# A change to a kernel

A Trainium2 kernel in raw Bass. Each change is traced through the code before it is run; then its result is given, and at the end why.

## The inputs

From the reference program:

~~~python
D_MODEL = 2048
BATCH = 1
SEQ = 128
DEPTH = 2
DEC_BATCH = 1
DEC_SEQ = 256
PAST_LEN = 128
GRID_W = 64
N_MIXERS = 2
N_NA_LAYERS = (DEPTH + 1) // 2
N_DN_LAYERS = DEPTH // 2
EPS = 1e-6
Q_BLOCK = 128
NA_HEADS = 16
NA_HEAD_DIM = D_MODEL // NA_HEADS
NA_WIDTH = NA_HEADS * NA_HEAD_DIM
NA_IN = 4 * NA_WIDTH
WIN_R = 8
WIN_C = 16
DN_K_HEADS = 16
DN_V_HEADS = 32
DN_HEAD_DIM = 128
DN_KEY_WIDTH = DN_K_HEADS * DN_HEAD_DIM
DN_VAL_WIDTH = DN_V_HEADS * DN_HEAD_DIM
DN_CONV_WIDTH = 2 * DN_KEY_WIDTH + DN_VAL_WIDTH
DN_IN = DN_CONV_WIDTH + DN_VAL_WIDTH + 4 * DN_V_HEADS
DN_CONV = 5
DN_CHUNK = 64
kernel_name = "hybrid_natten_deltanet_diffusion_step"
_drawn_inputs = setup_inputs
def setup_inputs(seed: int = 0) -> dict:
    key = jax.random.key(seed)
    ks = jax.random.split(key, 24)
    f32 = jnp.float32
    def nrm(k, shape, s=1.0):
        return jax.random.normal(k, shape, f32) * s
    dt = jnp.exp(jax.random.uniform(ks[19], (N_DN_LAYERS, 2, DN_V_HEADS), f32,
                                    jnp.log(1e-3), jnp.log(1e-1)))
    return {
        "x_prompt": nrm(ks[0], (BATCH, SEQ, D_MODEL)),
        "x_sample": nrm(ks[1], (DEC_BATCH, DEC_SEQ, D_MODEL)),
        "cache_na_k": nrm(ks[2], (DEC_BATCH, N_NA_LAYERS, PAST_LEN, NA_HEADS, NA_HEAD_DIM)),
        "cache_na_v": nrm(ks[3], (DEC_BATCH, N_NA_LAYERS, PAST_LEN, NA_HEADS, NA_HEAD_DIM)),
        "state_dn": nrm(ks[4], (DEC_BATCH, N_DN_LAYERS, 2, DN_V_HEADS, DN_HEAD_DIM, DN_HEAD_DIM), 0.1),
        "c": nrm(ks[5], (DEC_BATCH, D_MODEL)),
        "c_ctx": nrm(ks[6], (D_MODEL,)),
        "norm_w": 1.0 + nrm(ks[7], (DEPTH, D_MODEL), 0.02),
        "ada_w": nrm(ks[8], (DEPTH, D_MODEL, 3 * D_MODEL), 0.5 * D_MODEL ** -0.5),
        "ada_b": nrm(ks[9], (DEPTH, 3 * D_MODEL), 0.02),
        "na_w_in": nrm(ks[10], (N_NA_LAYERS, D_MODEL, NA_IN), D_MODEL ** -0.5),
        "na_w_out": nrm(ks[11], (N_NA_LAYERS, NA_WIDTH, D_MODEL), NA_WIDTH ** -0.5),
        "na_rpb": nrm(ks[12], (N_NA_LAYERS, NA_HEADS, 2 * WIN_R - 1, 2 * WIN_C - 1), 0.1),
        "dn_w_in": nrm(ks[13], (N_DN_LAYERS, D_MODEL, DN_IN), D_MODEL ** -0.5),
        "dn_conv_w": nrm(ks[14], (N_DN_LAYERS, DN_CONV, DN_CONV_WIDTH), DN_CONV ** -0.5),
        "dn_a_log": jnp.log(jax.random.uniform(ks[15], (N_DN_LAYERS, 2, DN_V_HEADS), f32, 1.0, 16.0)),
        "dn_dt_bias": jnp.log(jnp.expm1(dt)),
        "dn_norm_w": 1.0 + nrm(ks[16], (N_DN_LAYERS, DN_HEAD_DIM), 0.02),
        "dn_w_out": nrm(ks[17], (N_DN_LAYERS, DN_VAL_WIDTH, D_MODEL), DN_VAL_WIDTH ** -0.5),
        "final_norm_w": 1.0 + nrm(ks[18], (D_MODEL,), 0.02),
    }
def setup_inputs(seed=0):
    import zlib
    import numpy as np
    out = dict(_drawn_inputs(seed))
    spreads = {}
    factors = {'cache_na_k': 3.45,
     'cache_na_v': 2.822,
     'na_rpb': 64.0,
     'dn_norm_w': 27.072,
     'final_norm_w': 7.833}
    for name, (base, spread) in spreads.items():
        noise = np.random.default_rng([zlib.crc32(name.encode()), seed]).standard_normal(out[name].shape)
        drawn = base * np.exp(spread * noise) if base else spread * noise
        out[name] = __import__('jax').numpy.asarray(drawn.astype(out[name].dtype))
    for name, factor in factors.items():
        out[name] = (out[name] * factor).astype(out[name].dtype)
    return out
~~~

## The kernel

This version passes the check below. Parts that the changes do not touch are left out, as marked.

~~~python
from contextlib import ExitStack
import concourse.bass as bass
import numpy as np
from concourse import mybir
F32 = mybir.dt.float32
F32R = mybir.dt.float32r
ACT = mybir.ActivationFunctionType
ALU = mybir.AluOpType
AX_X = mybir.AxisListType.X
P = 128
D_MODEL = 2048
KT = D_MODEL // P
CTX = 128
LAT = 256
T = CTX + LAT
CHUNKS = T // P
# ... lines 17 to 20 left out
DN_K_HEADS = 16
# ... lines 22 to 31 left out
CONV_OUT = PADDED - 2 * PAD
# ... lines 33 to 39 left out
CONSTS = ["ident", "ones", "le", "ge", "gt", "lt", "near", "grid"]
def shape_constants():
# ... lines 42 to 46 left out
    tables = {"ident": m == i, "ones": m >= 0, "le": m <= i, "ge": m >= i, "gt": m > i, "lt": m < i,
              "near": m // 16 == i // 16, "grid": grid}
# ... lines 49 to 74 left out
    for n, item in enumerate(items):
        want = (n + 1) * len(parts) // (len(items) + 1)
        plan += parts[used:want] + [item]
        used = want
    return plan + parts[used:]
def with_ada(halves):
    plan = []
    for k in halves:
        plan += plan_fill([], [k]) + [("ada", k)]
    return plan
NA_PLAN = (with_ada([0, 1, 2, 3, 4]) + [("scores",)] + with_ada([5, 6]) + [("values",)] + plan_fill([], [7])
           + [("turn_probs",), ("ada", 7), ("attend",)])
NEWTON = 3
INVERT = [["ct"], ["p2", "p2t"], ["p4", "p4t", "x1"], ["p8t", "x2"], ["x3"], ["xt0"]]
for _n in range(1, NEWTON + 1):
    INVERT += [[f"t{_n}"], [f"xn{_n}", f"xt{_n}"]]
INVERT += [["res"], ["xf"]]
READ_BY_SCALAR = {"p2", "p2t", "p4", "p4t", "p8t", "xt0"} | {f"x{a}{n}" for a in "nt" for n in range(1, NEWTON + 1)}
_last = [("invert", n) for n in range(5, len(INVERT) - 1)] + [("recall", "A"), ("invert", len(INVERT) - 1)]
_scan = [("apply", "0"), ("apply", "A"), ("state", "A"), ("state", "0"), ("recall", "B"), ("apply", "B"), ("out",)]
DN_PLAN = (plan_fill([("decay", 0), ("decay", 1), ("broad", 1), ("decay", 2), ("broad", 2)], [0, 1])
           + plan_fill([], [2, 3, 4]) + [("norms",)] + plan_fill([], [5]) + [("gram",)]
# ... lines 97 to 102 stand in the diff
        what, arg = item[0], item[1] if len(item) > 1 else None
        if what == "decay":
            made.append((f"decay{arg}", "act"))
        elif what == "broad":
            made.append((f"broad{arg}", "act"))
        elif what == "norms":
            made += [("ss0", "act"), ("ss1", "act")]
        elif what == "gram":
            made += [(f"gram{c}", "dve") for c in range(CHUNKS)]
        elif what == "values":
            made.append((f"values{arg}", "dve"))
        elif what == "invert":
            for c in range(CHUNKS):
                made += [(f"{p}_{c}", "act" if p in READ_BY_SCALAR else "dve") for p in INVERT[arg]]
        elif what in ("recall", "apply"):
            made.append((f"{what}{arg}", "act" if what == "apply" and arg == "B" else "dve"))
        elif what == "state":
            made.append((f"state{arg}", "act" if arg == "0" else "dve"))
        elif what == "out_norm":
            made += [("on0", "act"), ("on1", "act")]
    return made
PRODUCTS = dn_products()
PRODUCT_AT = {name: n for n, (name, _) in enumerate(PRODUCTS)}
RING, RING_AT = 4, 2
assert len(PRODUCTS) % RING == 0
SCAN = {"0": (0, 0), "A": (1, 2), "B": (2, 1)}
def emit(nc, known, dram):
    steps = Steps(known)
    done = steps.done
    with ExitStack() as ctx:
# ... lines 133 to 136 left out
        banks = [ctx.enter_context(nc.psum_tensor(f"bank{n}", [P, 512], F32)) for n in range(8)]
# ... lines 138 to 144 left out
        K = {n: consts[:, j, :] for j, n in enumerate(CONSTS)}
# ... lines 146 to 155 left out
        TAB = [P, CHUNKS, 2, DN_V_HEADS]
# ... lines 157 to 159 left out
        bg = sb("bg", [P, CHUNKS, P])
        beta_now = sb("beta_now", [P, CHUNKS, 2, 2])
        g_now = sb("g_now", [P, CHUNKS, 2, 2])
# ... lines 163 to 188 left out
        V = region.take("V", [P, CHUNKS, P])
        gate_na = region.take("gate_na", [P, T])
        cache_k1 = region.take("cache_k1", [P, P])
# ... lines 192 to 194 left out
        probsT = region.take("probsT", [P, CTX + CHUNKS * LAT])
# ... lines 196 to 199 left out
        for c in range(CHUNKS):
            for name in ("mtr", "d", "e", "f", "g", "x"):
                inv[name, c] = region.take(f"inv_{name}{c}", [P, 4, P], F32R)
        overlay = Region(f32r_at - scratch_at)
        vn = {s: overlay.take(f"v_new{s}", [P, 4, P]) for s in "0AB"}
        vs = {s: overlay.take(f"v_state{s}", [P, 4, P]) for s in "0A"}
# ... lines 206 to 213 left out
        for c in range(CHUNKS):
            for name in ("c", "mt"):
                inv[name, c] = region.take(f"inv_{name}{c}", [P, 4, P])
        R = {"A": inv["mt", 1], "B": inv["mt", 2]}
# ... lines 218 to 220 left out
        dn_v = region.take("dn_v", [P, CHUNKS, 2, P])
        k_nat = region.take("k_nat", [P, CHUNKS, P])
        gram = region.take("gram", [P, 2, 2, P])
        decay = [region.take(f"decay{c}", [P, 4, P]) for c in range(CHUNKS)]
        q_dec = [None] + [region.take(f"q_dec{c}", [P, 4, P]) for c in (1, 2)]
        S = region.take("S", [P, 4, P])
# ... lines 227 to 248 left out
        def raw_wait(eng, phase, turn, k):
            n, _, per, _, _, _ = pos[phase]
            eng.wait_ge(raw_full[(n + k) % RAW_SLOTS], 16 * ((n + k) // RAW_SLOTS + 1) + turn * (16 * per // RAW_SLOTS))
            return (n + k) % RAW_SLOTS
        def split_place(phase, turn, k):
            n, m, per, split, _, _ = pos[phase]
# ... lines 255 to 259 left out
        def split_hi(act, phase, turn, k):
            raw_n, mk = split_place(phase, turn, k)
            _, _, per, split, _, _ = pos[phase]
# ... lines 263 to 274 left out
        def multiply(pe, phase, turn, k, part, hi, lo):
            raw_n, mk = split_place(phase, turn, k)
            _, m, per, split, t, tiles = pos[phase]
            tile, half = k // 2, k % 2
            bank = banks[(t + tile) % 2]
# ... lines 280 to 284 left out
            for j in range(part * each, (part + 1) * each):
# ... lines 286 to 288 left out
                nc.tensor.matmul(bank[:, 0:T], w_hi[:, slot, w], hi[:, kt, :], start=kt == 0, stop=False)
                nc.tensor.matmul(bank[:, 0:T], w_hi[:, slot, w], lo[:, kt, :], start=False, stop=False)
                last = nc.tensor.matmul(bank[:, 0:T], w_lo[:, slot, w], hi[:, kt, :], start=False, stop=kt == KT - 1)
            if part == FILL - 1:
                last.then_inc(s["halves_done"], 1)
        def tile_done(eng, phase, turn, tile):
            _, m, _, split, t, _ = pos[phase]
            eng.wait_ge(s["halves_done"], m + 2 * tile + 2 + turn * split)
            return banks[(t + tile) % 2]
        def tile_read(eng, phase, turn, tile):
            _, _, _, _, t, tiles = pos[phase]
# ... lines 300 to 302 left out
        def half_used(eng, phase, turn, k):
            n, _, per, _, _, _ = pos[phase]
            eng.wait_ge(consumed[(n + k) % RAW_SLOTS], (n + k) // RAW_SLOTS + 2 + turn * (per // RAW_SLOTS))
        def barrier(eng, me, phase):
            names = [p for p, _ in PHASES]
# ... lines 308 to 313 left out
        def ring(name):
            return banks[RING_AT + PRODUCT_AT[name] % RING]
        def ring_free(name):
            n = PRODUCT_AT[name] - RING
            before, reader = PRODUCTS[n]
            return reader, "v_newB" if before == "applyB" else before, n < 0
        def wait_steps(eng, turn, *which):
            latest = {}
            for engine, name, *back in which:
                at = steps.count(engine, name) - (steps.per_turn(engine) if back and back[0] else 0)
                latest[engine] = max(at, latest.get(engine, 0))
            for engine, at in latest.items():
                eng.wait_ge(steps.sems[engine], at + turn * steps.per_turn(engine) if steps.known else CREDIT)
# ... lines 327 to 348 left out
        def _(sp):
# ... lines 350 to 359 left out
        def _(pe):
            pe.sem_inc(s["tensor_steps"], CREDIT)
            pe.sem_inc(ada_used, 2)
            def sum_squares(pe, phase, turn):
                for k in range(KT):
                    wait_steps(pe, turn, ("act", f"square{k}"))
                    mm = nc.tensor.matmul(banks[2][:, 0:T], K["ones"], squares[:, k % 2, :], start=k == 0,
                                          stop=k == KT - 1)
                    done("pe", f"squared{k}", mm)
            def start(pe, phase, turn):
                pe.wait_ge(s["small_in"], 16 * SMALL_LOADS)
                sum_squares(pe, phase, turn)
            def ada_half(bank, weights, k):
                tile, half = k // 2, k % 2
                for j in range(HALF_K):
                    kt = half * HALF_K + j
                    mm = nc.tensor.matmul(bank[:, 2 * tile:2 * tile + 2], weights[:, j * P:(j + 1) * P],
                                          cond[:, kt, :], start=kt == 0, stop=kt == KT - 1)
                return mm
            def ada(pe, phase, turn):
                for g in range(2):
                    wait_steps(pe, turn, ("dve", f"mods{g}", 1))
                    for k in range(8):
                        slot = raw_wait(pe, phase, turn, 8 * g + k)
                        ada_half(banks[4 + g], raw[:, slot, :], k).then_inc(consumed[slot], 1)
            def na(pe, phase, turn):
                for item in NA_PLAN:
                    if item[0] == "part":
# ... lines 388 to 397 stand in the diff
                            mm = nc.tensor.matmul(banks[3 + r][:, LAT:T], q, cache_k1[:], start=True, stop=True)
                            done("pe", f"scores{r + 1}", mm)
                    elif item[0] == "values":
                        tile_read(pe, phase, turn, 2)
                        wait_steps(pe, turn, ("act", "V", 1))
                        for c in range(CHUNKS):
                            mm = nc.tensor.transpose(banks[5][:, c * P:(c + 1) * P], vT[:, c * P:(c + 1) * P], K["ident"])
                        done("pe", "values", mm)
                    elif item[0] == "turn_probs":
                        wait_steps(pe, turn, ("pool", "probs2"), ("dve", "probsT0", 1))
                        nc.tensor.transpose(banks[6][:, 0:P], probs[:, 0:P], K["ident"])
                        def turned(bank, at, c):
                            for r in range(2):
                                src = probs[:, CTX + r * T + c * P:CTX + r * T + (c + 1) * P]
                                mm = nc.tensor.transpose(bank[:, at + r * P:at + (r + 1) * P], src, K["ident"])
                            return mm
                        done("pe", "probsT0", turned(banks[6], P, 0))
                        turned(banks[2], 0, 1)
                        done("pe", "probsT1", turned(banks[2], LAT, 2))
                    elif item[0] == "attend":
                        wait_steps(pe, turn, ("dve", "probsT1"), ("act", "V"), ("pool", "cache_v1"))
# ... lines 419 to 434 left out
            def ba(pe, phase, turn):
# ... lines 436 to 439 left out
                for c in range(CHUNKS):
                    mm = nc.tensor.transpose(banks[2][:, c * P:(c + 1) * P], bgT[:, c * P:(c + 1) * P], K["ident"])
                done("pe", "bg", mm)
                wait_steps(pe, turn, ("dve", "bg"))
                for n, masks in enumerate((("le", "ge"), ("gt", "lt"), ("ones", "ones"))):
                    for c in range(CHUNKS):
                        for d in range(2):
                            at = (c * 2 + d) * DN_V_HEADS
                            mm = nc.tensor.matmul(banks[3 + n][:, at:at + DN_V_HEADS], K[masks[d]],
                                                  bg[:, c, 64 + 32 * d:96 + 32 * d], start=True, stop=True)
                    done("pe", f"sums{n}", mm)
            def dn(pe, phase, turn):
                o_bank = [banks[6], banks[7]]
                for item in DN_PLAN:
# ... lines 454 to 456 left out
                    elif what == "decay":
                        wait_steps(pe, turn, ("pool", f"g_mask{arg}"), ring_free(f"decay{arg}"))
                        for d, mask in enumerate(("gt", "lt")):
                            mm = nc.tensor.matmul(ring(f"decay{arg}")[:, 2 * d * P:(2 * d + 2) * P], K[mask],
# ... lines 461 to 463 left out
                    elif what == "broad":
                        wait_steps(pe, turn, ring_free(f"broad{arg}"))
                        mm = nc.tensor.matmul(ring(f"broad{arg}")[:], K["ones"],
                                              g_mask[:].rearrange("p v i -> p (v i)"), start=True, stop=True)
                        done("pe", f"broad{arg}", mm)
                    elif what == "norms":
                        for n in range(2):
                            wait_steps(pe, turn, ("pool", f"square{n}"), ring_free(f"ss{n}"))
                            mm = nc.tensor.matmul(ring(f"ss{n}")[:, 0:T], K["ones"], qk_sq[:, n, :], start=True, stop=True)
                            done("pe", f"ss{n}", mm)
                    elif what == "gram":
                        for c in range(CHUNKS):
                            wait_steps(pe, turn, ring_free(f"gram{c}"), ("dve", "unit1"))
                            kT = dn_qk[:, 1, c * P:(c + 1) * P]
                            bank = ring(f"gram{c}")
                            nc.tensor.matmul(bank[:, 0:P], kT, kT, start=True, stop=True)
                            nc.tensor.matmul(bank[:, P:2 * P], kT, dn_qk[:, 0, c * P:(c + 1) * P], start=True, stop=True)
                            mm = nc.tensor.transpose(bank[:, 2 * P:3 * P], kT, K["ident"])
                            done("pe", f"gram{c}", mm)
                    elif what == "values":
                        wait_steps(pe, turn, ring_free(f"values{arg}"), ("act", f"conv{2 + arg}"))
                        for c in range(CHUNKS):
                            at = c * P + (PAD if c else 0)
                            mm = nc.tensor.transpose(ring(f"values{arg}")[:, c * P:(c + 1) * P],
                                                     conv[:, arg, at:at + P], K["ident"])
                        done("pe", f"values{arg}", mm)
                    elif what == "invert":
                        for c in range(CHUNKS):
                            invert(pe, turn, arg, c)
                    elif what == "recall":
                        if arg == "B":
                            wait_steps(pe, turn, ring_free("recallB"), ("dve", "stateA"))
                        else:
                            pe.wait_ge(s["state_in"], 16 * (turn + 1) + (16 * GROUP if phase == "dn1" else 0))
                            wait_steps(pe, turn, ring_free("recallA"))
                        for d in range(2):
                            c = SCAN[arg][d]
                            mm = nc.tensor.matmul(ring(f"recall{arg}")[:, 2 * d * P:(2 * d + 2) * P],
                                                  dn_qk[:, 1, c * P:(c + 1) * P],
                                                  S[:, 2 * d:2 * d + 2, :].rearrange("p v e -> p (v e)"),
# ... lines 504 to 515 stand in the diff
                            mm = nc.tensor.matmul(ring(f"apply{arg}")[:, u * P:(u + 1) * P], inv["c", c][:, u, :],
# ... lines 517 to 525 stand in the diff
                                                  vs[arg][:, 2 * d:2 * d + 2, :].rearrange("p v e -> p (v e)"),
                                                  start=True, stop=True)
                        done("pe", f"state{arg}", mm)
                        if arg == "0":
                            outputs(pe, turn, "0")
                    elif what == "out":
                        outputs(pe, turn, "B")
                    elif what == "out_norm":
                        for v in range(2):
                            wait_steps(pe, turn, ring_free(f"on{v}"), ("act", f"o_sq{v}"))
# ... lines 536 to 546 stand in the diff
                        c, u = SCAN[step][d], 2 * d + v
                        mm = nc.tensor.matmul(o[:, c * P:(c + 1) * P], vn[step][:, u, :], decay[c][:, u, :],
                                              start=step == "A" and d == 0, stop=False, skip_group_check=True)
                        if step != "0":
                            mm = nc.tensor.matmul(o[:, c * P:(c + 1) * P], S[:, u, :], q_dec[c][:, u, :],
                                                  start=False, stop=step == "B" and d == 1, skip_group_check=True)
# ... lines 553 to 611 stand in the diff
        def _(act):
            act.sem_inc(s["scalar_steps"], CREDIT)
            def squares_of_x(act, phase, turn):
                for k in range(KT):
                    if k >= 2:
                        wait_steps(act, turn, ("pe", f"squared{k - 2}"))
                    done("act", f"square{k}", nc.scalar.activation(squares[:, k % 2, :], x[:, k, :], ACT.Square))
                wait_steps(act, turn, ("pe", f"squared{KT - 1}"))
                done("act", "log", nc.scalar.activation(logs[:], banks[2][:, 0:T], ACT.Ln, bias=bias_eps[:, 0:1],
                                                        scale=1.0 / D_MODEL))
                wait_steps(act, turn, ("act", "log"))
                done("act", "rstd", nc.scalar.activation(rstd[:], logs[:], ACT.Exp, scale=-0.5))
            def start(act, phase, turn):
                small = [(consts[:], "consts"), (cond[:], "cond"), (ada_b[:], "ada_b"), (norm_w[:], "norm_w"),
                         (cache_k[:], "cache_k"), (cache_v[:], "cache_v"),
                         (conv_w[:], "conv_w"), (alog_dt[:, 0:2], "alog_dt"), (dn_norm_w[:], "dn_norm_w")]
                for dst, name in small:
                    act.dma_start(dst, dram[name]).then_inc(s["small_in"], 16)
                act.dma_start(x[:], dram["x"]).then_inc(s["small_in"], 16)
                for row in range(ROWS):
                    for keys in range(ROWS):
                        rel = bass.AP(dram["rpb"].tensor, (ROWS - 1 - row + keys) * GRID_W * BIAS_W + GRID_W - 1,
# ... lines 634 to 654 left out
            def na(act, phase, turn):
                for item in NA_PLAN:
                    if item[0] == "part" and item[2] == 0:
                        k = item[1]
                        split_hi(act, phase, turn, k + LOOKAHEAD)
                        if k == 2:
                            bank = tile_done(act, phase, turn, 0)
                            nc.scalar.activation(qk[:, 0, :], bank[:, 0:T], ACT.Copy, scale=SCALE).then_inc(s["evacuated"], 1)
                        elif k == 4:
                            bank = tile_done(act, phase, turn, 1)
                            wait_steps(act, turn, ("pool", "cache_k1"))
                            nc.scalar.activation(qk[:, 1, :], bank[:, 0:T], ACT.Copy).then_inc(s["evacuated"], 1)
                        elif k == 6:
                            bank = tile_done(act, phase, turn, 2)
                            wait_steps(act, turn, ("pool", "cache_v1"))
                            nc.scalar.activation(vT[:], bank[:, 0:T], ACT.Copy).then_inc(s["evacuated"], 1)
                    elif item[0] == "scores":
                        for r in range(3):
                            wait_steps(act, turn, ("dve", f"max{r}"))
                            wide = slice(0, CTX) if r == 0 else slice(0, T)
                            dst = probs[:, 0:CTX] if r == 0 else probs[:, CTX + (r - 1) * T:CTX + r * T]
                            if r == 0:
                                wait_steps(act, turn, ("pe", "probsT1", 1))
                            done("act", f"exp{r}", nc.scalar.activation(
                                dst, banks[2 + r][:, wide], ACT.Exp, bias=stats[:, 0, r:r + 1],
# ... lines 680 to 683 left out
                    elif item[0] == "turn_probs":
                        bank = tile_done(act, phase, turn, 3)
                        wait_steps(act, turn, ("dve", "y", 1))
                        nc.scalar.activation(gate_na[:], bank[:, 0:T], ACT.Silu).then_inc(s["evacuated"], 1)
# ... lines 688 to 694 left out
            def ba(act, phase, turn):
                for k in range(2):
                    split_hi(act, phase, turn, k + LOOKAHEAD)
                bank = tile_done(act, phase, turn, 0)
                done("act", "exp_b", nc.scalar.activation(bt[0:64, :], bank[0:64, 0:T], ACT.Exp, scale=-1.0))
                act.wait_ge(s["small_in"], 16 * SMALL_LOADS)
                nc.scalar.activation(bt2[64:128, :], bank[64:128, 0:T], ACT.Identity,
# ... lines 702 to 709 left out
                for n, dst in enumerate((neg_egc, beta_egl, egl)):
                    wait_steps(act, turn, ("pe", f"sums{n}"))
                    done("act", f"table{n}", nc.scalar.activation(dst[:].rearrange("p c d h -> p (c d h)"),
                                                                  banks[3 + n][:, 0:CHUNKS * 2 * DN_V_HEADS], ACT.Exp))
            def dn(act, phase, turn):
# ... lines 715 to 717 left out
                act.dma_start(S[:], dram["state"][bass.ds(head, 1)].rearrange("a p u e -> p (a u) e"))\
                    .then_inc(s["state_in"], 16)
                def copy(name, dst, src, *others):
                    wait_steps(act, turn, ("pe", name), *others)
                    done("act", name, nc.scalar.activation(dst, src, ACT.Copy))
                for item in DN_PLAN:
                    what, arg = item[0], item[1] if len(item) > 1 else None
                    if what == "part" and item[2] == 0:
                        split_hi(act, phase, turn, arg + LOOKAHEAD)
                        if arg in (2, 4, 6, 8):
                            j = arg // 2 - 1
                            bank = tile_done(act, phase, turn, j)
                            wait_steps(act, turn, ("dve", f"conv{(j + 2) % 4}", j < 2))
                            nc.scalar.activation(padded[:, j % 2, PAD:PAD + CTX], bank[:, 0:CTX], ACT.Copy)
                            nc.scalar.activation(padded[:, j % 2, LAT_AT:LAT_AT + LAT], bank[:, CTX:T], ACT.Copy)\
                                .then_inc(s["evacuated"], 1)
                    if what == "part" and item[2] == 2 and arg in (2, 4, 6, 8):
                        j = arg // 2 - 1
                        wait_steps(act, turn, ("dve", f"conv{j}"))
                        if j < 2:
                            wait_steps(act, turn, ("pe", "recallB", 1), ("pool", "q_dec2", 1))
# ... lines 739 to 743 left out
                    if what == "part" and item[2] == 1 and arg == 11:
                        bank = tile_done(act, phase, turn, 4)
                        nc.scalar.activation(y_row(2 * turn), bank[:, 0:T], ACT.Silu).then_inc(s["evacuated"], 1)
                    if what == "decay":
                        wait_steps(act, turn, ("pe", f"decay{arg}"), ("pe", "outB", 1))
                        done("act", f"decay{arg}", nc.scalar.activation(decay[arg][:].rearrange("p u i -> p (u i)"),
                                                                        ring(f"decay{arg}")[:], ACT.Exp))
                    elif what == "broad":
                        wait_steps(act, turn, ("pe", f"broad{arg}"))
                        done("act", f"broad{arg}", nc.scalar.activation(q_dec[arg][:].rearrange("p u i -> p (u i)"),
                                                                        ring(f"broad{arg}")[:], ACT.Exp))
                    elif what == "norms":
                        for n in range(2):
                            wait_steps(act, turn, ("pe", f"ss{n}"))
                            done("act", f"ss{n}", nc.scalar.activation(qk_rs[:, n, :], ring(f"ss{n}")[:, 0:T], ACT.Ln,
                                                                       bias=bias_eps[:, 0:1]))
                            wait_steps(act, turn, ("act", f"ss{n}"))
                            extra = {"bias": bias_eps[:, 1:2]} if n == 0 else {}
                            done("act", f"rs{n}", nc.scalar.activation(qk_rs[:, n, :], qk_rs[:, n, :], ACT.Exp,
                                                                       scale=-0.5, **extra))
                    elif what == "invert":
                        for c in range(CHUNKS):
                            for name in INVERT[arg]:
                                if name in READ_BY_SCALAR:
                                    slot = {"p2": "f", "p2t": "g", "p4": "d", "p4t": "e", "p8t": "f"}.get(
                                        name, "g" if name.startswith("xt") else "x")
                                    if name == "xt0":
                                        wait_steps(act, turn, ("dve", f"x1_{c}"))
                                    others = [("pe", f"xt{name[2:]}_{c}")] if name.startswith("xn") else []
                                    copy(f"{name}_{c}", inv[slot, c][:].rearrange("p u i -> p (u i)"),
                                         ring(f"{name}_{c}")[:], *others)
                    elif what == "apply":
                        wait_steps(act, turn, ("pe", f"apply{arg}"))
                        for u in range(4):
                            c, d = SCAN[arg][u // 2], u // 2
                            i = nc.scalar.activation(vn[arg][:, u, :], ring(f"apply{arg}")[:, u * P:(u + 1) * P],
                                                     ACT.Copy, scale=beta_now[:, c, d, u % 2:u % 2 + 1])
                        done("act", f"v_new{arg}", i)
                    elif what == "state" and arg == "0":
                        copy("state0", s_out[:].rearrange("p u e -> p (u e)"), ring("state0")[:])
                        wait_steps(act, turn, ("act", "state0"))
                        act.dma_start(dram["state_out"][bass.ds(head, 1)].rearrange("a p u e -> p (a u) e"), s_out[:])\
                            .then_inc(s["state_out"], 16)
                    elif what == "out_norm":
                        bank = tile_done(act, phase, turn, 5)
                        nc.scalar.activation(y_row(2 * turn + 1), bank[:, 0:T], ACT.Silu).then_inc(s["evacuated"], 1)
                        wait_steps(act, turn, ("pe", "outB"))
                        for v in range(2):
                            done("act", f"o_sq{v}", nc.scalar.activation(o_sq[:, v, :], banks[6 + v][:, 0:T], ACT.Square))
                        for v in range(2):
                            wait_steps(act, turn, ("pe", f"on{v}"))
                            done("act", f"on{v}", nc.scalar.activation(o_rs[:, v, :], ring(f"on{v}")[:, 0:T], ACT.Ln,
                                                                       bias=bias_eps[:, 0:1], scale=1.0 / P))
# ... lines 797 to 814 left out
        def _(dve):
# ... lines 816 to 818 left out
            def start(dve, phase, turn):
# ... lines 820 to 822 left out
                done("dve", "twice", nc.vector.tensor_scalar(twice[:], K["ident"], 2.0, None, ALU.mult))
# ... lines 824 to 852 left out
            def na(dve, phase, turn):
                for item in NA_PLAN:
                    if item[0] == "part" and item[2] == 0:
                        split_lo(dve, phase, turn, item[1] + LOOKAHEAD)
                    elif item[0] == "scores":
                        for r in range(3):
# ... lines 859 to 866 left out
                            wide = slice(0, CTX) if r == 0 else slice(0, T)
                            done("dve", f"max{r}", nc.vector.tensor_reduce(stats[:, 0, r:r + 1], banks[2 + r][:, wide],
# ... lines 869 to 872 left out
                    elif item[0] == "turn_probs":
                        for n in range(2):
                            wait_steps(dve, turn, ("pe", f"probsT{n}"), ("pe", "attend", True))
                            dst = probsT[:, 0:CTX + LAT] if n == 0 else probsT[:, CTX + LAT:CTX + 3 * LAT]
                            src = banks[6][:, 0:CTX + LAT] if n == 0 else banks[2][:]
                            done("dve", f"probsT{n}", nc.vector.tensor_copy(dst, src))
# ... lines 879 to 893 left out
            def out(dve, phase, turn, last=False):
                layer = 0 if phase == "out0" else 1
                dve.wait_ge(s["x_in"], {"out0": 16, "outA": 32, "outB": 48}[phase])
                for k in range(4):
                    if not last or k + LOOKAHEAD < 4:
                        split_lo(dve, phase, turn, k + LOOKAHEAD)
                    if k % 2:
                        tile = k // 2
                        bank = tile_done(dve, phase, turn, tile)
                        m = 2 * turn + tile
                        for g, sl in ((0, slice(0, CTX)), (1, slice(CTX, T))):
                            xs = x[:, bass.ds(m, 1), sl].rearrange("p a t -> p (a t)")
                            gate = mods[:, bass.ds(m + (layer * 3 + 2) * KT, 1), g:g + 1].rearrange("p a b -> p (a b)")
                            i = nc.vector.scalar_tensor_tensor(xs, bank[:, sl], gate, xs, ALU.mult, ALU.add)
# ... lines 908 to 932 left out
            def dn(dve, phase, turn):
# ... lines 934 to 943 left out
                for item in DN_PLAN:
                    what, arg = item[0], item[1] if len(item) > 1 else None
                    if what == "part" and item[2] == 0:
                        split_lo(dve, phase, turn, arg + LOOKAHEAD)
                        if arg in (2, 4, 6, 8):
# ... lines 949 to 954 left out
                            for t in range(CONV):
                                w = conv_w[:, bass.ds(head, 1), j, t:t + 1].rearrange("p a b -> p (a b)")
                                src = padded[:, j % 2, t:t + CONV_OUT]
                                dst = conv[:, j % 2, :]
                                if t == 0:
                                    i = nc.vector.tensor_scalar(dst, src, w, None, ALU.mult)
                                else:
                                    wait_steps(dve, turn, ("dve", f"tap{j}{t - 1}"))
                                    i = nc.vector.scalar_tensor_tensor(dst, src, w, dst, ALU.mult, ALU.add)
                                done("dve", f"tap{j}{t}" if t < CONV - 1 else f"conv{j}", i)
                    elif what == "gram":
# ... lines 966 to 969 left out
                        for c in range(CHUNKS):
                            bank = ring(f"gram{c}")
                            if c:
                                wait_steps(dve, turn, ("pe", f"gram{c}"), ("dve", f"c{c - 1}"), ("pool", f"masked{c - 1}"))
                            else:
                                wait_steps(dve, turn, ("pe", "gram0"), ("pool", "masked2", True),
                                           ("pe", "stateA", True), ("pe", "state0", True))
                            for n, masks in enumerate((("lt", "gt"), ("le", "ge"))):
                                for d in range(2):
                                    nc.vector.tensor_tensor(gram[:, d, n, :], bank[:, n * P:(n + 1) * P], K[masks[d]], ALU.mult)
                            done("dve", f"gram{c}", nc.vector.tensor_copy(k_nat[:, c, :], bank[:, 2 * P:3 * P]))
# ... lines 981 to 986 left out
                    elif what == "values":
                        wait_steps(dve, turn, ("pe", f"values{arg}"))
                        done("dve", f"values{arg}", nc.vector.tensor_copy(
                            dn_v[:, :, arg, :], ring(f"values{arg}")[:, 0:T].rearrange("p (c e) -> p c e", c=CHUNKS)))
                    elif what == "invert":
                        for c in range(CHUNKS):
                            invert(dve, turn, arg, c)
                    elif what == "recall":
                        wait_steps(dve, turn, ("pe", f"recall{arg}"))
                        for u in range(4):
                            c = SCAN[arg][u // 2]
                            i = nc.vector.scalar_tensor_tensor(R[arg][:, u, :], ring(f"recall{arg}")[:, u * P:(u + 1) * P],
                                                               table(neg_egc, c, u // 2, u % 2), dn_v[:, c, u % 2, :],
                                                               ALU.mult, ALU.add)
                        done("dve", f"recall{arg}", i)
                    elif what == "apply" and arg != "B":
                        wait_steps(dve, turn, ("act", f"v_new{arg}"))
                        for u in range(4):
                            i = nc.vector.tensor_scalar(vs[arg][:, u, :], ring(f"apply{arg}")[:, u * P:(u + 1) * P],
                                                        table(beta_egl, SCAN[arg][u // 2], u // 2, u % 2), None, ALU.mult)
                        done("dve", f"apply{arg}", i)
                    elif what == "state" and arg == "A":
                        wait_steps(dve, turn, ("pe", "stateA"), ("pe", "outA"))
                        for u in range(4):
                            i = nc.vector.scalar_tensor_tensor(S[:, u, :], S[:, u, :],
                                                               table(egl, SCAN["A"][u // 2], u // 2, u % 2),
                                                               ring("stateA")[:, u * P:(u + 1) * P], ALU.mult, ALU.add)
# ... lines 1014 to 1019 left out
            def invert(dve, turn, stage, c):
                wide = [P, 4, P]
                ident = K["ident"].unsqueeze(1).broadcast_to(wide)
                near = K["near"].unsqueeze(1).broadcast_to(wide)
                two = twice[:].unsqueeze(1).broadcast_to(wide)
                def psum(name):
                    wait_steps(dve, turn, ("pe", f"{name}_{c}"))
                    return ring(f"{name}_{c}")[:].rearrange("p (u i) -> p u i", u=4)
                if stage == 0:
                    src = psum("ct")
                    done("dve", f"mt{c}", nc.vector.tensor_tensor(inv["mt", c][:], src, ident, ALU.add))
                    done("dve", f"ct_{c}", nc.vector.tensor_tensor(inv["e", c][:], src, near, ALU.mult))
                for name in INVERT[stage]:
                    if name in ("x1", "x2", "x3"):
                        src = psum(name)
                        done("dve", f"{name}_{c}", nc.vector.tensor_tensor(inv["x", c][:], src, inv["x", c][:].bitcast(F32),
                                                                          ALU.add))
                        wait_steps(dve, turn, ("dve", f"{name}_{c}"))
                    elif name[0] == "t" or name == "res":
                        src = psum(name)
                        done("dve", f"{name}_{c}", nc.vector.scalar_tensor_tensor(
                            inv["d", c][:], src, -1.0, ident if name == "res" else two, ALU.mult, ALU.add))
                    elif name == "xf":
                        src = psum(name)
                        done("dve", f"xf_{c}", nc.vector.tensor_tensor(inv["c", c][:], src, inv["x", c][:].bitcast(F32), ALU.add))
# ... lines 1045 to 1052 left out
        def _(pool):
            pool.sem_inc(s["pool_steps"], CREDIT)
            def lone():
                pool.sem_inc(s["pool_waits"], 1)
            def start(pool, phase, turn):
                pool.wait_ge(s["small_in"], 16 * SMALL_LOADS)
                for r in range(2):
                    grid = K["grid"][:, 0:GRID_W].unsqueeze(1).broadcast_to([P, NA_HEADS * ROWS, GRID_W])
# ... lines 1061 to 1066 left out
            def na(pool, phase, turn):
# ... lines 1068 to 1077 left out
                done("pool", "cache_k1", nc.gpsimd.tensor_copy(
                    cache_k1[:], cache_k[:, bass.ds(turn, 1), :].rearrange("p a k -> p (a k)")))
# ... lines 1080 to 1109 left out
            def dn(pool, phase, turn):
                grp = 0 if phase == "dn0" else GROUP
                head = turn + grp
                def masks(c, name, pe_name, back):
                    wait_steps(pool, turn, ("pe", pe_name, back), ("dve", "g_now"))
                    lone()
                    for u in range(4):
                        d, v = u // 2, u % 2
                        i = nc.gpsimd.tensor_scalar(g_mask[:, u, :], K["le" if d == 0 else "ge"],
# ... lines 1119 to 1121 left out
                for item in DN_PLAN:
# ... lines 1123 to 1130 left out
                    elif what == "gram":
                        for c in range(CHUNKS):
                            wait_steps(pool, turn, ("dve", f"c{c}"))
                            near = K["near"].unsqueeze(1).broadcast_to([P, 4, P])
                            ident = K["ident"].unsqueeze(1).broadcast_to([P, 4, P])
# ... lines 1136 to 1139 left out
                            done("pool", f"near{c}", nc.gpsimd.tensor_tensor(inv["d", c][:], inv["c", c][:], near, ALU.mult))
                            wait_steps(pool, turn, ("pool", f"near{c}"))
                            done("pool", f"x0{c}", nc.gpsimd.tensor_tensor(inv["x", c][:], ident,
# ... lines 1143 to 1147 left out
                    elif what == "invert" and arg == 0:
                        for c in range(CHUNKS):
                            wait_steps(pool, turn, ("dve", f"mt{c}"))
                            lone()
                            done("pool", f"mtr{c}", nc.gpsimd.tensor_copy(inv["mtr", c][:], inv["mt", c][:]))
# ... lines 1153 to 1166 left out
def layouts(a):
# ... lines 1168 to 1187 left out
    state = a["state_dn"][0, 0].reshape(2, DN_K_HEADS, 2, P, P)
# ... lines 1189 to 1191 left out
    return {
# ... lines 1193 to 1205 left out
        "state": state.transpose(1, 3, 0, 2, 4).reshape(DN_K_HEADS, P, 4, P),
# ... lines 1207 to 1209 left out
def build(nc, shapes):
    def declare(nc):
        dram = {n: nc.dram_tensor(f"in_{n}", shape, F32, kind="ExternalInput").ap() for n, shape in shapes.items()}
        dram |= {n: nc.dram_tensor(f"out_{n}", shape, F32, kind="ExternalOutput").ap() for n, shape in OUTS.items()}
# ... lines 1214 to 1218 left out
def kernel(**inputs):
# ... lines 1220 to 1226 left out
    state = got["out_state_out"].reshape(DN_K_HEADS, P, 2, 2, P).transpose(2, 0, 3, 1, 4)
    return (np.ascontiguousarray(y[None, :CTX]), np.ascontiguousarray(y[None, CTX:]),
            np.ascontiguousarray(got["out_k_out"].transpose(2, 0, 1)[None, None]),
            np.ascontiguousarray(got["out_v_out"].transpose(2, 0, 1)[None, None]),
            np.ascontiguousarray(state.reshape(1, 1, 2, DN_V_HEADS, P, P)))
~~~

## The check

Each version is built for the chip and then run in the instruction-level simulator with its race detector on. The run must end, and the outputs must be finite and agree with the reference within bounds. A version can fail by a data race, a semaphore race, a deadlock, NaN or inf, wrong values, a read of memory that it has not written, or a refusal by the build. The simulator fills memory that was never written with NaN and refuses most reads of bytes that still belong to an earlier tile. The race detector takes semaphore waits and drains, with what follows from them, as order. Queue order serves between TensorE's matmuls and transposes, except in the row-tile case below; on another engine it does not order a compute instruction's write after an earlier compute instruction's read, whatever the distance. It also counts as data races, when nothing orders them, two engines on one PSUM bank and 32-partition quadrant, reads included; two matmuls from different row tiles of one tiling mode into one bank and quadrant; and two Pool instructions in which different Q7 cores both read or both write the same 16 partitions, the cores being counted from each operand's start partition. A wait on an engine's compute instruction covers its earlier compute instructions. Most reads of SBUF or PSUM bytes last written under another tensor's name are refused, padding included.

## Change 1, to the kernel above

~~~diff
--- before.py
+++ after.py
@@ -97,6 +97,16 @@
            + plan_fill([("invert", 0), ("invert", 1)], [6]) + [("values", 0)]
            + plan_fill([("invert", 2), ("invert", 3), ("invert", 4)], [7, 8]) + [("values", 1)]
            + plan_fill(_last + _scan, [9, 10, 11]) + [("out_norm",)])
+INVERT_OPERANDS = {"p2": ("e", "d"), "p2t": ("d", "e"), "p4": ("g", "f"), "p4t": ("f", "g"), "x1": ("g", "x"),
+                   "p8t": ("d", "e"), "x2": ("e", "x"), "x3": ("f", "x"), "t": ("mtr", "x"), "xn": ("g", "d"),
+                   "xt": ("d", "g"), "xf": ("g", "d")}
+INVERT_NEEDS = {"ct": [("dve", "c")], "p2": [("pool", "near"), ("dve", "ct_")], "p2t": [],
+                "p4": [("act", "p2t_")], "p4t": [], "x1": [("pool", "x0")],
+                "p8t": [("act", "p4t_")], "x2": [("dve", "x1_")], "x3": [("act", "p8t_"), ("dve", "x2_")],
+                "xt0": [("dve", "x3_")], "res": [("act", f"xt{NEWTON}_")], "xf": [("dve", "res_")]}
+for _n in range(1, NEWTON + 1):
+    INVERT_NEEDS |= {f"t{_n}": [("act", f"xt{_n - 1}_"), ("pool", "mtr")], f"xn{_n}": [("dve", f"t{_n}_")],
+                     f"xt{_n}": []}
 def dn_products():
     made = []
     for item in DN_PLAN:
@@ -388,10 +398,9 @@
                         multiply(pe, phase, turn, item[1], item[2], h_hi, h_lo)
                     elif item[0] == "scores":
                         tile_read(pe, phase, turn, 1)
-                        wait_steps(pe, turn, ("dve", "probsT1", 1))
+                        wait_steps(pe, turn, ("dve", "y", 1), ("pool", "cache_k1"))
                         mm = nc.tensor.matmul(banks[2][:, 0:CTX], qk[:, 0, 0:CTX], qk[:, 1, 0:CTX], start=True, stop=True)
                         done("pe", "scores0", mm)
-                        wait_steps(pe, turn, ("dve", "y", 1), ("pool", "cache_k1"))
                         for r in range(2):
                             q = qk[:, 0, CTX + r * P:CTX + (r + 1) * P]
                             nc.tensor.matmul(banks[3 + r][:, 0:LAT], q, qk[:, 1, CTX:T], start=True, stop=True)
@@ -504,12 +513,8 @@
                                                   start=True, stop=True)
                         done("pe", f"recall{arg}", mm)
                     elif what == "apply":
-                        wait_steps(pe, turn, ring_free(f"apply{arg}"))
-                        if arg == "0":
-                            wait_steps(pe, turn, ("dve", "values1"))
-                        else:
-                            wait_steps(pe, turn, ("dve", f"recall{arg}"))
-                        wait_steps(pe, turn, ("dve", f"xf_{CHUNKS - 1}"))
+                        wait_steps(pe, turn, ring_free(f"apply{arg}"), ("dve", f"xf_{CHUNKS - 1}"),
+                                   ("dve", "values1" if arg == "0" else f"recall{arg}"))
                         for u in range(4):
                             c = SCAN[arg][u // 2]
                             rhs = dn_v[:, 0, u % 2, :] if arg == "0" else R[arg][:, u, :]
@@ -517,9 +522,9 @@
                                                   rhs, start=True, stop=True)
                         done("pe", f"apply{arg}", mm)
                     elif what == "state":
-                        wait_steps(pe, turn, ring_free(f"state{arg}"), ("dve", f"apply{arg}"))
                         if arg == "A":
                             outputs(pe, turn, "A")
+                        wait_steps(pe, turn, ring_free(f"state{arg}"), ("dve", f"apply{arg}"))
                         for d in range(2):
                             mm = nc.tensor.matmul(ring(f"state{arg}")[:, 2 * d * P:(2 * d + 2) * P],
                                                   k_nat[:, SCAN[arg][d], :],
@@ -536,11 +541,8 @@
                             mm = nc.tensor.matmul(ring(f"on{v}")[:, 0:T], K["ones"], o_sq[:, v, :], start=True, stop=True)
                             done("pe", f"on{v}", mm)
             def outputs(pe, turn, step):
-                wait_steps(pe, turn, ("act", f"v_new{step}"), ("pool", "masked2"))
-                if step != "0":
-                    wait_steps(pe, turn, ("pool", "q_dec2"))
-                if step == "A":
-                    wait_steps(pe, turn, ("dve", "o_n1", 1))
+                wait_steps(pe, turn, ("act", f"v_new{step}"), ("pool", "masked2"), ("pool", "q_dec2"), ("dve", "xf_2"),
+                           ("dve", "o_n1", True))
                 for v in range(2):
                     o = banks[6 + v]
                     for d in range(2):
@@ -553,59 +555,30 @@
                 done("pe", f"out{step}", mm)
             def invert(pe, turn, stage, c):
                 g = {n: inv[n, c] for n in ("c", "mt", "mtr", "d", "e", "f", "g", "x")}
+                def out_of(name):
+                    wait_steps(pe, turn, ring_free(f"{name}_{c}"), *[(e, f"{n}{c}") for e, n in INVERT_NEEDS[name]])
+                    return ring(f"{name}_{c}")
                 def four(name, lhs, rhs, wide=False):
-                    wait_steps(pe, turn, ring_free(f"{name}_{c}"))
+                    bank = out_of(name)
                     for u in range(4):
-                        a, b = g[lhs][:, u, :], g[rhs][:, u, :]
-                        if wide:
-                            b = b.bitcast(F32)
-                        mm = nc.tensor.matmul(ring(f"{name}_{c}")[:, u * P:(u + 1) * P], a, b, start=True, stop=True)
+                        b = g[rhs][:, u, :]
+                        mm = nc.tensor.matmul(bank[:, u * P:(u + 1) * P], g[lhs][:, u, :], b.bitcast(F32) if wide else b,
+                                              start=True, stop=True)
                     done("pe", f"{name}_{c}", mm)
                 def turned(name, src):
-                    wait_steps(pe, turn, ring_free(f"{name}_{c}"))
+                    bank = out_of(name)
                     for u in range(4):
                         a = g[src][:, u, :]
-                        if src == "x":
-                            a = a.bitcast(F32)
-                        mm = nc.tensor.transpose(ring(f"{name}_{c}")[:, u * P:(u + 1) * P], a, K["ident"])
+                        mm = nc.tensor.transpose(bank[:, u * P:(u + 1) * P], a.bitcast(F32) if src == "x" else a, K["ident"])
                     done("pe", f"{name}_{c}", mm)
-                if stage == 0:
-                    wait_steps(pe, turn, ("dve", f"c{c}"))
-                    turned("ct", "c")
-                elif stage == 1:
-                    wait_steps(pe, turn, ("pool", f"near{c}"), ("dve", f"ct_{c}"))
-                    four("p2", "e", "d")
-                    four("p2t", "d", "e")
-                elif stage == 2:
-                    wait_steps(pe, turn, ("act", f"p2t_{c}"), ("pool", f"x0{c}"))
-                    four("p4", "g", "f")
-                    four("p4t", "f", "g")
-                    four("x1", "g", "x")
-                elif stage == 3:
-                    wait_steps(pe, turn, ("act", f"p4t_{c}"), ("dve", f"x1_{c}"))
-                    four("p8t", "d", "e")
-                    four("x2", "e", "x")
-                elif stage == 4:
-                    wait_steps(pe, turn, ("act", f"p8t_{c}"), ("dve", f"x2_{c}"))
-                    four("x3", "f", "x")
-                elif stage == 5:
-                    wait_steps(pe, turn, ("dve", f"x3_{c}"))
-                    turned("xt0", "x")
-                elif stage < len(INVERT) - 2:
-                    n, second = (stage - 6) // 2 + 1, (stage - 6) % 2
-                    if not second:
-                        wait_steps(pe, turn, ("act", f"xt{n - 1}_{c}"), ("pool", f"mtr{c}"))
-                        four(f"t{n}", "mtr", "x")
+                for name in INVERT[stage]:
+                    if name in ("ct", "xt0"):
+                        turned(name, "c" if name == "ct" else "x")
+                    elif name == "res":
+                        four(name, "mt", "x", wide=True)
                     else:
-                        wait_steps(pe, turn, ("dve", f"t{n}_{c}"))
-                        four(f"xn{n}", "g", "d")
-                        four(f"xt{n}", "d", "g")
-                elif stage == len(INVERT) - 2:
-                    wait_steps(pe, turn, ("act", f"xt{NEWTON}_{c}"))
-                    four("res", "mt", "x", wide=True)
-                else:
-                    wait_steps(pe, turn, ("dve", f"res_{c}"))
-                    four("xf", "g", "d")
+                        kind = name if name in INVERT_OPERANDS else name.rstrip("0123456789")
+                        four(name, *INVERT_OPERANDS[kind])
             run(pe, "pe", {"start": start, "ada": ada, "na": na, "out0": out, "norm1": sum_squares, "ba": ba,
                            "dn0": dn, "outA": out, "dn1": dn, "outB": out, "norm2": sum_squares})
         @block.scalar
~~~

### Trace

1. The hunks in order.
 - Hunk 1 adds `INVERT_OPERANDS` and `INVERT_NEEDS`, which map product names to `inv` slots and to step names.
 - Hunk 2 (`na`, "scores") replaces the wait on `("dve", "probsT1", 1)` before bank 2 by `("dve", "y", 1), ("pool", "cache_k1")`, moved up from below.
 - Hunk 3 (`apply`) merges three or four waits into one call.
 - Hunk 4 (`state`) moves `outputs(pe, turn, "A")` ahead of the wait on ring space and `apply{arg}`; banks 6, 7 and a ring bank.
 - Hunk 5 (`outputs`) merges the conditional waits, makes them unconditional, and adds `xf_2`.
 - Hunk 6 (`invert` on the tensor queue) drives the stages from the tables; ring banks 2 to 5, slots c, mt, mtr, d, e, f, g, x.

2. Does every name resolve? `kind = name if name in INVERT_OPERANDS else name.rstrip("0123456789")`. For `p2`, `p2t`, `p4`, `p4t`, `x1`, `x2`, `x3`, `p8t` and `xf` the key is present. `t1` becomes "t", `xn3` becomes "xn", `xt3` becomes "xt". `ct` and `xt0` go to `turned`, and `res` to the wide branch. `INVERT_NEEDS` holds `ct`, `xt0`, `res`, `xf` and, by the loop for 1 to 3, `t`, `xn`, `xt`. No KeyError remains.

3. Step names formed with c = 0: "c0", "near0", "ct_0", "p2t_0", "x00", "x1_0", "xt0_0", "mtr0". The printed emitters use `f"near{c}"`, `f"x0{c}"`, `f"mtr{c}"`, `f"ct_{c}"`, `f"{name}_{c}"`; `c{c}` is waited for elsewhere on Vector and Pool under the same name. They match.

4. Operands, old against new. p2 (e,d), p2t (d,e), p4 (g,f), p4t (f,g), x1 (g,x), p8t (d,e), x2 (e,x), x3 (f,x), t (mtr,x), xn (g,d), xt (d,g), res (mt,x with bitcast), xf (g,d). Each equals the removed call. Dtypes: mt and c are F32 and the rest F32R, with `bitcast(F32)` on x in `res` and `xt0`, as before. PSUM outputs remain four blocks of 128 columns, 512 F32, one bank.

5. Is a wait lost when a stage's wait is split over its products? In stage 2 the old code waited for `x0{c}` before p4. The new p4 waits for `p2t_` only and reads g and f, both written by ScalarE; `p2t` follows `p2` in that engine's steps. x1 then waits for x0 before reading x. In stage 3, p8t reads d and e, which are p4 and p4t, covered by `act p4t_`; x2 reads e and x and waits for `x1_`. `p2t`, `p4t` and `xt` have empty needs, but each follows a product that reads the same two slots under a wait. Those close.

6. Could an early p8t let a writer overtake a reader? The ScalarE copy of p8t writes f, last read by p4t on the tensor queue before p8t, and the copy waits for `("pe", "p8t_c")`, which covers the earlier instructions. Slot x: Vector writes x1 after waiting for PE x1. Slot g: the xt0 copy waits for PE xt0, after PE x1 read g. Nothing overtakes.

7. Newton trips. For n = 1: t1 waits for `xt0_` (act) and mtr, and reads x, which x3 last wrote; xt0 had already waited for x3. Middle, n = 2: t2 waits for act `xt1_`; ScalarE issues xn1 before xt1, so x is covered as well. Last: res waits for `xt3_`, and xf waits for `res_` while reading g (xt3) and d (res). mt is read in res; its Vector writer `mt{c}` precedes `ct_{c}`, already awaited at p2. All closed.

8. Merging in `wait_steps`: `latest[engine] = max(at, latest.get(engine, 0))`. A merged call waits for the largest count per engine, and the counts of one engine grow monotonically. A wait on an engine's compute instruction covers its earlier compute instructions, so the maximum implies all the separate waits. `ring_free` returns (reader, name, back), the three-element form the unpacking takes. The product order loops `INVERT[arg]` as `dn_products` does, so ring positions are unchanged.

9. Scores: is bank 2 still protected? Its last Vector reader in the previous turn is the probsT1 copy. Vector's y product comes after attend in the plan, and attend on the tensor queue waits for `("dve", "probsT1")`. So y of the previous turn is later than probsT1 and covers it. ScalarE's exp0 read of bank 2 precedes probs, which the tensor queue awaited in `turn_probs`. On the first turn the back count falls in or before the preceding steps, and the y count is the higher one.

10. Could the moved wait deadlock? y of the previous turn depends on attend of the previous turn, already issued. cache_k1: ScalarE waits for it before evacuating tile 1, and `tile_read(pe, phase, turn, 1)` stands just before. It is therefore already complete. No cycle.

11. Apply: xf_2 with values1 or recall{arg}, all on Vector; the maximum covers all of them. `inv["c", c]` is read after xf of every chunk. The overlay writes `vn` and `vs` follow PE apply through `("pe", f"apply{arg}")` and act `v_new`, so inv readers are finished. Closed.

12. State A: `outputs` now runs before the wait on Vector applyA. Does it read anything applyA writes? It reads `vn["A"]`, decay, S and q_dec; applyA writes `vs["A"]`. vn is covered by act `v_newA`, decay by act order and masked2, q_dec by Pool q_dec2. S arrived by the DMA awaited in recallA, and Vector's rewrite of S waits for both stateA and outA. The state matmuls, which read `vs`, still wait for applyA before issue.

13. Could banks 6 and 7 collide? Previous-turn readers are ScalarE o_sq and Vector's output normalisation. The `("dve", "o_n1", True)` wait is kept for step A, the first writer; the tensor queue itself waited for o_sq before `on{v}`. The ring uses banks 2 to 5 and projections banks 0 and 1. The Trainium skill's PSUM page names bank and quadrant sharing by two engines as the hazard, and the kept wait separates them.

14. Added waits in steps 0 and B: xf_2 and the previous turn's o_n1, and in step 0 also q_dec2. Step A comes first in `_scan` and already waited for them, so 0 and B find them met. For step A itself, xf_2 was awaited at apply. Pool's q_dec2 does not wait for this turn's outputs in any way that the old step A wait did not already require. No new cycle.

15. Weighing: no printed wait is weakened below its reader, and the tables reproduce the old operands. The riskiest access is the early `outputs(pe, turn, "A")`, closed by `("act", f"v_new{step}")` and the kept o_n1 wait; next is bank 2 at scores0, closed by y following probsT1. The forecast is that the version will pass.

Verdict before the run: it passes the check (chance of passing: 95 in 100).

### Result

The version failed with a data race.

~~~text
RaceCondition: Single-core race (core 0)
WRITE(inv_d2_82) without proper synchronization with prior op READ(inv_d2_82) which is Pool instruction #320, but this WRITE is only synchronized with Pool instructions through #319.
Prior Instruction I-7280 :  PL TensorTensor wait:S[pool_steps]>=R[Pool_tmp_7277] out=[dt.float32r@inv_x2_86_set:[[512, 128], [1, 512]]] in=[dt.float32@consts_set:[[1024, 128], [0, 4], [1, 128]], dt.float32@inv_d2_82_set:[[512, 128], [1, 512]]] op=AluOpType.subtract  update:S[pool_steps]++1
Current Instruction I-4074 : ACT Activation wait:S[tensor_steps]>=R[Activation_tmp_4071] out=[dt.float32r@inv_d2_82_set:[[512, 128], [1, 512]]] in=[dt.float32@bank4_set:[[512, 128], [1, 512]], 0, 1, 0] func=ActivationFunctionType.Copy  update:S[scalar_steps]++1
Prior Instruction Traceback:
  File 
~~~

## Trying a fix

Pool instruction #320, I-7280, is the subtraction of `x02`: it reads `inv_d2` and writes `inv_x2`. ScalarE's I-4074 copies a PSUM bank into `inv_d2`; the `slot` table makes that the `p4_2` copy. Its only printed wait is on tensor `p4_2`. `p4` now needs only `p2t_`, and `p2` needs `near2`, so ScalarE learns of Pool through #319, one short of `x02`. The old stage 2 wait put `x0{c}` before `p4`. The line `"p4": [("act", "p2t_")], "p4t": [], "x1": [("pool", "x0")],` delays that wait until after `p4`, too late for the overwrite of d. The traceback is cut after "File". The repair must order every `p4` copy after `x0`. Putting `x0` back at `p4` does so for all chunks, and still protects `x1`, issued later on the same queue.

~~~diff
--- before.py
+++ after.py
@@ -102,5 +102,5 @@
                    "xt": ("d", "g"), "xf": ("g", "d")}
 INVERT_NEEDS = {"ct": [("dve", "c")], "p2": [("pool", "near"), ("dve", "ct_")], "p2t": [],
-                "p4": [("act", "p2t_")], "p4t": [], "x1": [("pool", "x0")],
+                "p4": [("act", "p2t_"), ("pool", "x0")], "p4t": [], "x1": [],
                 "p8t": [("act", "p4t_")], "x2": [("dve", "x1_")], "x3": [("act", "p8t_"), ("dve", "x2_")],
                 "xt0": [("dve", "x3_")], "res": [("act", f"xt{NEWTON}_")], "xf": [("dve", "res_")]}
~~~

Tensor `p4` waits for `x0{c}`, and ScalarE's copy waits for `p4`, so Pool's read of d precedes its overwrite. The removed code had the same order, so no new cycle or semaphore count arises. The dropped `x1_` need at `p8t` looks safe, since `p8t` writes f, which only `p4` and `p4t` read. The moved `outputs` and the scores wait could still hide a second fault, but their printed readers are covered. Chance of passing: 93 in 100.

The patched version passed the check.

The pass confirms that the missing order was the `x0` need at `p4`, and shows no second fault; the patched version was not run on a chip. The patch cures it, giving up the later wait at `x1`: `p4` and `p4t` no longer start before `x0`. A wait in ScalarE's `p4` copy would also do. The forecast's "only `p4` and `p4t` read" is false: `x3` reads f too, after `p8t`.

## Why change 1 failed

By the check's rule, a ScalarE write needs semaphore order after an earlier Pool read. Before the change, the copy inherited it through tensor `p4`.

On a chip the order is missing too: the Trainium skill's overview says engines synchronize only through semaphores and calls unsynced access a real hazard. An early copy would corrupt x0. Whether timing would expose it was not run.

The trace in hindsight. Step 5 is the wrong one. It noted that the old code "waited for `x0{c}` before p4" and that the new p4 does not, then closed on p4's own operands, g and f, and on x1's read of x. It assumed the wait served only the tensor queue's reads. It also served ScalarE's write.

Step 6 asked the right question, but tried p8t, x1 and xt0 (slots f, x and g) and never p4's slot d. The printed slot map `"p4": "d"` and Pool's wait for `near{c}` before x0, which hints that x0 reads `inv["d", c]` (its operand line is left out), would have pointed to the pair. Stage 1 runs for all three chunks before stage 2, so each later `near` covers the `x0` of the chunk before it. The trip at c = 2, where no later `near` covers x0, would have shown which chunk fails.

Step 6's "Nothing overtakes" is therefore false. Step 15's "no printed wait is weakened below its reader" is false for the same pair.

To carry over. When a wait moves from one product to a later one on the issuing queue, list which other engines write after the earlier product's completion, and check that every reader of those overwritten slots is still awaited, including for the last chunk, which no later chunk's wait covers.
